# A change to a kernel

A Trainium2 kernel in raw Bass. Each change is traced through the code before it is run; then its result is given, and at the end why.

## The inputs

From the reference program:

~~~python
D_MODEL = 1024
BATCH = 1
SEQ = 256
DEPTH = 2
N_MIXERS = 4
N_MEM = 256
HEAD_DIM = 64
MEM_HEADS = 4
MEM_WIDTH = MEM_HEADS * HEAD_DIM
MLA_HEADS = 12
MLA_Q_LORA = 384
MLA_KV_LORA = 256
MLA_NOPE = 64
MLA_ROPE = 32
MLA_V = 64
ROPE_THETA = 10000.0
Q_BLOCK = 128
A_IN = MLA_Q_LORA + MLA_KV_LORA + MLA_ROPE + MEM_WIDTH
A_OUT = MLA_HEADS * MLA_V + MEM_WIDTH
DIL_GROUPS = ((128, 1), (512, 4), (2048, 16))
DIL_HEADS = 8
DIL_BLOCK = 64
DIL_QKV = len(DIL_GROUPS) * 3 * DIL_HEADS * HEAD_DIM
B_IN = DIL_QKV + MEM_WIDTH
B_OUT = DIL_HEADS * HEAD_DIM + MEM_WIDTH
ALIBI_MAX = 8.0
CONV_CH = 768
CONV_WIDTH = 31
C_IN = 2 * CONV_CH + MEM_WIDTH
C_OUT = CONV_CH + MEM_WIDTH
SC_CH = 768
SC_WIDTH = 3
D_IN = 3 * SC_CH + MEM_WIDTH
D_OUT = SC_CH + MEM_WIDTH
D_FF = 2816
EPS = 1e-6
NEG = -1e30
kernel_name = "hybrid_interleaved_mla_dilated_conformer_shortconv_encoder"
_drawn_inputs = setup_inputs
def setup_inputs(seed: int = 0) -> dict:
    key = jax.random.key(seed)
    ks = jax.random.split(key, 32)
    f32 = jnp.float32
    def w(k, shape, fan_in):
        return jax.random.normal(k, shape, f32) * fan_in ** -0.5
    def gain(k, shape):
        return 1.0 + 0.05 * jax.random.normal(k, shape, f32)
    na, nb_, nc, nd = _n_uses(0), _n_uses(1), _n_uses(2), _n_uses(3)
    offset = jax.random.randint(ks[2], (BATCH, 1), 0, 4096, dtype=jnp.int32)
    positions = offset + jnp.arange(SEQ, dtype=jnp.int32)[None, :]
    return {
        "x": jax.random.normal(ks[0], (BATCH, SEQ, D_MODEL), f32),
        "mem": jax.random.normal(ks[1], (BATCH, N_MEM, D_MODEL), f32),
        "positions": positions,
        "norm_g": gain(ks[3], (DEPTH, 7, D_MODEL)),
        "ffn_w_gate": w(ks[4], (DEPTH, 2, D_MODEL, D_FF), D_MODEL),
        "ffn_w_up": w(ks[5], (DEPTH, 2, D_MODEL, D_FF), D_MODEL),
        "ffn_w_down": w(ks[6], (DEPTH, 2, D_FF, D_MODEL), D_FF),
        "mem_w_kv": w(ks[7], (DEPTH, D_MODEL, 2 * MEM_WIDTH), D_MODEL),
        "a_w_in": w(ks[8], (na, D_MODEL, A_IN), D_MODEL),
        "a_q_norm": gain(ks[9], (na, MLA_Q_LORA)),
        "a_kv_norm": gain(ks[10], (na, MLA_KV_LORA)),
        "a_w_uq": w(ks[11], (na, MLA_Q_LORA, MLA_HEADS * (MLA_NOPE + MLA_ROPE)), MLA_Q_LORA),
        "a_w_ukv": w(ks[12], (na, MLA_KV_LORA, MLA_HEADS * (MLA_NOPE + MLA_V)), MLA_KV_LORA),
        "a_w_out": w(ks[13], (na, A_OUT, D_MODEL), A_OUT),
        "b_w_in": w(ks[14], (nb_, D_MODEL, B_IN), D_MODEL),
        "b_w_out": w(ks[15], (nb_, B_OUT, D_MODEL), B_OUT),
        "c_w_in": w(ks[16], (nc, D_MODEL, C_IN), D_MODEL),
        "c_conv_w": w(ks[17], (nc, CONV_WIDTH, CONV_CH), CONV_WIDTH),
        "c_conv_b": 0.02 * jax.random.normal(ks[18], (nc, CONV_CH), f32),
        "c_ln_g": gain(ks[19], (nc, CONV_CH)),
        "c_ln_b": 0.02 * jax.random.normal(ks[20], (nc, CONV_CH), f32),
        "c_w_out": w(ks[21], (nc, C_OUT, D_MODEL), C_OUT),
        "d_w_in": w(ks[22], (nd, D_MODEL, D_IN), D_MODEL),
        "d_conv_w": w(ks[23], (nd, SC_WIDTH, SC_CH), SC_WIDTH),
        "d_w_out": w(ks[24], (nd, D_OUT, D_MODEL), D_OUT),
    }
def setup_inputs(seed=0):
    import zlib
    import numpy as np
    out = dict(_drawn_inputs(seed))
    spreads = {}
    factors = {}
    for name, (base, spread) in spreads.items():
        noise = np.random.default_rng([zlib.crc32(name.encode()), seed]).standard_normal(out[name].shape)
        drawn = base * np.exp(spread * noise) if base else spread * noise
        out[name] = __import__('jax').numpy.asarray(drawn.astype(out[name].dtype))
    for name, factor in factors.items():
        out[name] = (out[name] * factor).astype(out[name].dtype)
    return out
~~~

## The kernel

This version passes the check below. Parts that the changes do not touch are left out, as marked.

~~~python
from contextlib import ExitStack
import numpy as np
import concourse.bass as bass
from concourse import mybir
F32 = mybir.dt.float32
F32R = mybir.dt.float32r
I32 = mybir.dt.int32
ALU = mybir.AluOpType
ACT = mybir.ActivationFunctionType
AX_X = mybir.AxisListType.X
P = 128
D = 1024
KT = D // P
SEQ = 256
NT = SEQ // P
NMEM = 256
# ... lines 17 to 19 left out
HD = 64
# ... lines 21 to 23 left out
QK = NOPE + ROPE
# ... lines 25 to 31 left out
RING = 3
LOOKAHEAD = 2
# ... lines 34 to 36 left out
FILLERS = (0, 2, 1, 1, 0, 0)
COUNTS = (FFN_PIECES, MIX0_PIECES, FFN_PIECES + 1, FFN_PIECES + 1, MIX1_PIECES, FFN_PIECES)
BASES = tuple(sum(COUNTS[:s]) for s in range(len(COUNTS)))
PIECES = sum(COUNTS)
FFNS = {0: 0, 2: 1, 3: 2, 5: 3}
# ... lines 42 to 47 stand in the diff
TP2 = float(np.float32(np.float64(2 * np.pi - TP1) // 2.0 ** -21 * 2.0 ** -21))
TP3 = float(2 * np.pi - TP1 - TP2)
ROUND = float(1.5 * 2 ** 23)
# ... lines 51 to 54 left out
          (0, 1, 0, 0), (1, 0, 1, 0), (0, 0, 1, 0), (0, 1, 0, 0), (0, 1, 0, 0), (0, 1, 0, 0),
          (0, 0, 1, 0), (0, 1, 0, 0), (0, 1, 0, 0), (0, 1, 0, 0), (0, 0, 0, 0), (0, 1, 1, 1)]
# ... lines 57 to 62 stand in the diff
G_KV = G_Q + QL // P
G_N = G_KV + KVL // P
def build(nc, x_in, mem_in, pos_in, stream, gcols, grows, consts, out):
    with ExitStack() as ctx:
# ... lines 67 to 74 left out
        work = sb("work", [P, NT, D])
        junk = sb("junk", [P, D])
        h_hi = sb("h_hi", [P, KT, SEQ], F32R)
        h_lo = sb("h_lo", [P, KT, SEQ], F32R)
        memT = sb("memT", [P, KT, NMEM])
        m_hi = sb("m_hi", [P, KT, NMEM], F32R)
        m_lo = sb("m_lo", [P, KT, NMEM], F32R)
        a_hi = sb("a_hi", [P, 4, SEQ], F32R)
        a_lo = sb("a_lo", [P, 4, SEQ], F32R)
        kmT = sb("kmT", [P, 2, NMEM])
        vm = sb("vm", [P, 2, MEM_HEADS * HD])
        qmT = sb("qmT", [P, 2, SEQ])
# ... lines 87 to 91 left out
        ang = sb("ang", [P, NT, 6, 16])
        cc = sb("cc", [P, NT, 32])
        ss = sb("ss", [P, NT, 32])
# ... lines 95 to 106 left out
        ps = ctx.enter_context(nc.psum_tensor("ps", [P, 8, 512], F32))
# ... lines 108 to 126 left out
        ident = cst[:, C_ID:C_ID + P]
# ... lines 128 to 132 left out
        ident_in, consts_in, gcol_in, mem_in_s, pos_s = (sem(n) for n in (
# ... lines 134 to 136 left out
        half_set, rope_step, rope_sin, rope_ready = (sem(n) for n in (
            "half_set", "rope_step", "rope_sin", "rope_ready"))
        ms_ready, ve_ready, rstd_ready = sem("ms_ready"), sem("ve_ready"), sem("rstd_ready")
        x_ready, xn_a, xn_d, xT_done, h_hi_ready, h_lo_ready = (sem(n) for n in (
            "x_ready", "xn_a", "xn_d", "xT_done", "h_hi_ready", "h_lo_ready"))
        y_done, yg_done = sem("y_done"), sem("yg_done")
        memn_ready, memT_done, memT_ready = sem("memn_ready"), sem("memT_done"), sem("memT_ready")
# ... lines 144 to 158 left out
        def gain(layer, r, kt):
            c = (layer * 7 + r) * KT + kt
            return gcol[:, c:c + 1]
# ... lines 162 to 169 left out
        for s in range(len(BASES)):
# ... lines 171 to 175 left out
            return rstd[:, k:k + 1], k + 1
        def parts_of(key):
            return 1 if key[0] in ("cq", "ckv") else 2
        def sums_before(k):
            return sum(parts_of(key) for key in SQUARES[:k])
        def y_of(s, t):
            return (y_done, s + 1) if t == 0 else (w_used, BASES[s] + COUNTS[s])
        def up_of(c):
            return (up_done, c // 2 + 1) if c % 2 == 0 else (w_used, BASES[1] + 7 + c // 2)
        def chunk(c):
# ... lines 186 to 194 left out
        def evacuated(k):
            count = sum(2 if STEPS1[i][0] == "qk" else 1 for i in range(k % 2, k + 1, 2))
            return (z1_a, z1_d)[k % 2], count
# ... lines 198 to 200 left out
        def _(sp):
            for t in range(NT):
                sp.dma_start(x[:, t, :], x_in[t]).then_inc(x_in_s[t], 16)
            sp.dma_start(cst[:, 0:P], consts[:, 0:P]).then_inc(ident_in, 16)
            sp.dma_start(gcol[:, :], gcols).then_inc(gcol_in, 16)
# ... lines 206 to 213 left out
            sp.wait_ge(xT_done, NT * KT // 2)
            for t in range(NT):
                sp.dma_start(work[:, t, :], mem_in[t]).then_inc(mem_in_s, 16)
            for s, base in enumerate(BASES):
                a = base + 6
                start = RING if s == 0 else BASES[s - 1] + 6
# ... lines 220 to 235 left out
            for t in range(NT):
                for b in range(2):
                    cols = slice(b * D // 2, (b + 1) * D // 2)
                    sp.wait_ge(x_ready, 2 * (NT * (len(BASES) - 1) + t) + b + 1)
                    sp.dma_start(out[t][:, cols], x[:, t, cols]).then_inc(out_done, 16)
            sp.wait_ge(out_done, 16 * NT * 2)
        @block.gpsimd
        def _(pool):
# ... lines 244 to 246 left out
            def link(ins):
                steps[0] += 1
                ins.then_inc(rope_step, 1)
                pool.wait_ge(rope_step, steps[0])
            def rotary_angles():
# ... lines 252 to 273 left out
                pool.wait_ge(rope_sin, 2)
                pool.tensor_copy(cc[:, :, 16:32], cc[:, :, 0:16]).then_inc(rope_ready, 1)
                pool.tensor_scalar(ss[:, :, 0:16], ss[:, :, 16:32], -1.0, None, ALU.mult).then_inc(rope_ready, 1)
# ... lines 277 to 298 left out
        def _(act):
            def mean_square(key, src, scale, half=0):
# ... lines 301 to 305 left out
                act.activation(junk[:, c:c + src.shape[-1]], src, ACT.Square, scale=scale,
                               accum_out=stat_ms[:, k, half:half + 1]).then_inc(ms_ready, 1)
            def normalise(s, t):
                r, ready = root_of(("x", s, t))
                act.wait_ge(rstd_ready, ready)
                act.activation(work[:, t, 0:D // 2], x[:, t, 0:D // 2], ACT.Copy, scale=r).then_inc(xn_a, 1)
            def split(n, slot, count, half=None):
                if half != 1:
                    act.wait_ge(w_landed[slot], 16 * count)
                    if not isinstance(n, int) or n >= RING:
                        act.wait_ge(w_used, n - (RING - 1))
                c = slice(0, PIECE) if half is None else slice(half * PIECE // 2, (half + 1) * PIECE // 2)
                act.activation(w_hi[:, slot, c], raw[:, slot, c],
                               ACT.Copy).then_inc(hi_ready, 2 if half is None else 1)
            def ahead(n, half=None):
                n += LOOKAHEAD
                if n < PIECES:
                    split(n, n % RING, n // RING + 1, half)
            def mean_square_x(s, t):
                for b in range(2):
                    if s == 0:
                        act.wait_ge(x_in_s[t], 16)
# ... lines 328 to 339 stand in the diff
                for t in range(NT):
                    act.wait_ge(*y_of(s, t))
                    for b in range(2):
                        if b:
# ... lines 344 to 358 stand in the diff
                    act.wait_ge(a_done, F - 1)
                act.activation(silu_g[:, f % 2, :], ps[:, GU_BANK[s] + f % 2, 0:SEQ], ACT.Silu).then_inc(silu_done, 1)
            def act_hi(F, f, slot, used):
                act.wait_ge(a_done, F + 1)
# ... lines 363 to 375 stand in the diff
                act.wait_ge(memT_ready, KT // 2)
                for kt in range(KT):
                    act.activation(m_hi[:, kt, :], memT[:, kt, :], ACT.Copy,
                                   scale=gain(layer, 6, kt)).then_inc(m_hi_ready, 1)
            def ffn(s):
                base, F0 = BASES[s] + FILLERS[s], FT * FFNS[s]
# ... lines 382 to 396 stand in the diff
                    r = (base - 1 + LOOKAHEAD) % RING
                    q = (base - 1 + LOOKAHEAD) // RING
                    act_hi(F - 1, 1, 1, None)
                    split(n + 2, r, c + q + 1)
                    silu(s, F, 0)
                    split(n + 3, (r + 1) % RING, c + q + 1 + (r + 1) // RING)
                    act_hi(F, 0, 0, n + 2)
# ... lines 404 to 409 stand in the diff
                n = base + 3 * last - 1
                act_hi(F0 + FT - 3, 1, 1, None)
                ahead(n)
                silu(s, F0 + FT - 2, 0)
                act_hi(F0 + FT - 2, 0, 2, None)
                ahead(n + 1)
                silu(s, F0 + FT - 1, 1)
                act_hi(F0 + FT - 1, 1, 3, None)
                ahead(n + 2)
                post_norm(s)
            unit = [0]
            def tick(s, count=1):
                u0, units = UNITS[s]
                for i in range(unit[0], unit[0] + count):
                    if 2 <= i < len(units) + 2:
                        kind, h, t = units[i - 2]
                        u = u0 + i - 2
                        n = 512 if kind == "dil" else SEQ
# ... lines 428 to 430 left out
                        act.activation(probT[:, i % 2, 0:n], ps[:, PT_BANK, 0:n],
                                       ACT.Copy).then_inc(pT_ready, 1)
                    if i < len(units):
                        kind, h, t = units[i]
                        u = u0 + i
                        n = 512 if kind == "dil" else SEQ
# ... lines 437 to 439 left out
                        src = sbias[:, i % 2, :] if kind == "dil" else ps[:, S_BANK + i % 2, 0:SEQ]
                        act.activation(prob[:, i % 2, 0:n], src, ACT.Exp, bias=neg_max[:, u:u + 1],
                                       accum_out=den[:, u:u + 1]).then_inc(p_done, 1)
                unit[0] += count
            def beside(s, n, ticks):
                ahead(n, 0)
                tick(s, ticks[0])
                ahead(n, 1)
                tick(s, sum(ticks[1:]))
            def out_hi(s, g):
# ... lines 450 to 452 left out
                act.activation(dst, ps[:, PT_BANK, :], ACT.Copy).then_inc(oh_hi, 1)
# ... lines 454 to 458 left out
            def mem_keys(s):
                act.wait_ge(w_used, BASES[s] + 1)
                act.activation(kmT[:, :, :].rearrange("p a b -> p (a b)"), ps[:, Y_BANK[s - 1], :],
                               ACT.Copy).then_inc(km_ready, 1)
            def mixer0():
# ... lines 464 to 472 left out
                act.activation(qmT[:, :, :].rearrange("p a b -> p (a b)"), ps[:, 4, :], ACT.Copy,
                               scale=HD ** -0.5).then_inc(qm_ready, 1)
                act.wait_ge(latT_done, 1)
                for c in range(5):
                    g = gcol[:, (G_Q + c):(G_Q + c + 1)]
                    act.activation(m_hi[:, c, :], ps[:, 5 + c // 2, c % 2 * SEQ:(c % 2 + 1) * SEQ], ACT.Copy,
                                   scale=g).then_inc(lat_hi, 1)
                def take(c):
# ... lines 481 to 486 left out
                    act.activation(tok[:, c % 4, :, 0:own].rearrange("p (b h) n -> p b h n", b=2),
                                   src[:, :, :, 0:own], ACT.Copy).then_inc(tok_a, 1)
                def turned(c):
# ... lines 490 to 492 left out
                    act.activation(dst.rearrange("p (b h) n -> p b h n", b=2),
                                   ps[0:QK, 2 * t:2 * t + 2, 0:3 * P].rearrange("p b (h n) -> p b h n", h=3),
                                   ACT.Copy, scale=QK ** -0.5 if is_q else 1.0).then_inc(tokT_a, 1)
                tick(s)
                for piece, ticks in enumerate(TICKS0):
# ... lines 498 to 507 left out
                mem_gain(1)
                out_his(s, base + 10, TICKS0_OUT)
                post_norm(s)
            def mixer1():
                s, base = 4, BASES[4]
                ahead(base)
                act.wait_ge(w_used, base + 1)
                act.activation(qmT[:, :, :].rearrange("p a b -> p (a b)"), ps[:, 0, :], ACT.Copy,
                               scale=HD ** -0.5).then_inc(qm_ready, 1)
                for j, (kind, g, p) in enumerate(STEPS1):
# ... lines 518 to 524 left out
                    if j % 2 == 0:
                        act.wait_ge(w_used, n + 1)
                        if kind == "qk":
                            act.activation(q1T[:, g, p, :], ps[:, b, 0:SEQ], ACT.Copy,
                                           scale=HD ** -0.5).then_inc(z1_a, 1)
                            act.activation(k1T[:, g, p, :], ps[:, b, SEQ:2 * SEQ], ACT.Copy).then_inc(z1_a, 1)
                        else:
                            dst, src = value_rows(kind, p, b)
                            act.activation(dst, src, ACT.Copy).then_inc(z1_a, 1)
                out_his(s, base + 19, TICKS1_OUT)
                post_norm(s)
# ... lines 536 to 550 stand in the diff
                elif s == 4:
                    mixer1()
                else:
                    ffn(s)
        @block.vector
        def _(dve):
            def split(n, slot, half=None):
                dve.wait_ge(hi_ready, 2 * n + (1 if half == 0 else 2))
                c = slice(0, PIECE) if half is None else slice(half * PIECE // 2, (half + 1) * PIECE // 2)
                dve.tensor_tensor(w_lo[:, slot, c], raw[:, slot, c], w_hi[:, slot, c].bitcast(F32),
                                  ALU.subtract).then_inc(lo_ready, 2 if half is None else 1)
            def ahead(n, half=None):
                n += LOOKAHEAD
                if n < PIECES:
                    split(n, n % RING, half)
            def normalise(s, t):
# ... lines 567 to 580 stand in the diff
                for t in range(NT):
                    r, ready = root_of(("y", s, t))
                    squared = sums_before(ready - 1)
                    dve.wait_ge(g_row_in, 16 * (s + 1))
                    for b in (1, 0):
                        half = slice(b * D // 2, (b + 1) * D // 2)
# ... lines 587 to 590 left out
                        dve.tensor_tensor(work[:, t, half], ps[:, Y_BANK[s] + 2 * t + b, :], g_row[:, half],
                                          ALU.mult).then_inc(yg_done, 1)
                    if s < 5 and t == NT - 1:
                        normalise(s + 1, 0)
                    dve.wait_ge(yg_done, 2 * (NT * s + t + 1))
                    dve.wait_ge(rstd_ready, ready)
                    for b in range(2):
                        half = slice(b * D // 2, (b + 1) * D // 2)
# ... lines 599 to 607 stand in the diff
                if not isinstance(F, int) or F >= 2:
                    dve.wait_ge(a_hi_ready, F - 1)
                dve.tensor_tensor(act_f[:, f % 2, :], silu_g[:, f % 2, :], ps[:, GU_BANK[s] + 2 + f % 2, 0:SEQ],
                                  ALU.mult).then_inc(a_done, 1)
            def act_lo(F, f, slot):
                dve.wait_ge(a_hi_ready, F + 1)
                dve.tensor_tensor(a_lo[:, slot, :], act_f[:, f % 2, :], a_hi[:, slot, :].bitcast(F32),
                                  ALU.subtract).then_inc(a_lo_ready, 1)
            def mem_norm():
                for t in range(NT):
                    r, ready = root_of(("mem", 0, t))
                    dve.wait_ge(rstd_ready, ready)
                    dve.tensor_scalar(work[:, t, :], work[:, t, :], r, None,
                                      ALU.mult).then_inc(memn_ready, 1)
            def mem_gain(layer):
                for kt in range(KT):
                    dve.wait_ge(m_hi_ready, KT * layer + kt + 1)
                    dve.scalar_tensor_tensor(m_lo[:, kt, :], memT[:, kt, :], gain(layer, 6, kt),
                                             m_hi[:, kt, :].bitcast(F32), ALU.mult,
                                             ALU.subtract).then_inc(m_lo_ready, 1)
            def ffn(s):
                base, F0 = BASES[s] + FILLERS[s], FT * FFNS[s]
                ahead(base)
                act_mul(s, F0, 0, base)
                if s == 0:
                    mem_norm()
# ... lines 634 to 641 stand in the diff
                    r = (base - 1 + LOOKAHEAD) % RING
                    act_lo(F - 1, 1, 1)
                    split(n + 2, r)
                    act_mul(s, F, 0, n)
                    split(n + 3, (r + 1) % RING)
                    act_lo(F, 0, 0)
# ... lines 648 to 653 stand in the diff
                n = base + 3 * last - 1
                act_lo(F0 + FT - 3, 1, 1)
                ahead(n)
                act_mul(s, F0 + FT - 2, 0, n)
                act_lo(F0 + FT - 2, 0, 2)
                ahead(n + 1)
                act_mul(s, F0 + FT - 1, 1, n + 1)
                act_lo(F0 + FT - 1, 1, 3)
                ahead(n + 2)
                post_norm(s)
            def mem_values(s):
                n, b = (BASES[1] + 2, 1) if s == 1 else (BASES[3] + 1, Y_BANK[2])
# ... lines 666 to 668 left out
            def tick(s, count=1):
                u0, units = UNITS[s]
                for i in range(unit[0], unit[0] + count):
                    if i < len(units):
# ... lines 673 to 675 left out
                        src = ps[:, S_BANK + i % 2, 0:SEQ]
                        if kind == "dil":
                            if i >= 2:
                                dve.wait_ge(p_done, u - 1)
                            dve.scalar_tensor_tensor(sbias[:, i % 2, :], dist[:, t, :], -(ALIBI_STEP ** (h + 1)),
                                                     ps[:, S_BANK + i % 2, :], ALU.mult, ALU.add).then_inc(sb_done, 1)
# ... lines 682 to 685 left out
                    if 3 <= i < len(units) + 3:
# ... lines 687 to 691 left out
                        dve.tensor_scalar(work[:, t, c:c + HD], ps[:, O_BANK, 0:HD], rden[:, u:u + 1], None,
                                          ALU.mult).then_inc(o_ready, 1)
# ... lines 694 to 704 left out
            def out_lo(s, g):
# ... lines 706 to 709 left out
                dve.tensor_tensor(lo, ps[:, PT_BANK, :], hi.bitcast(F32), ALU.subtract).then_inc(oh_lo, 1)
# ... lines 711 to 715 left out
            def rotate(dst, src, temp, cos, sin, done, temps):
                lo, hi = slice(0, 16), slice(16, 32)
                dve.tensor_tensor(temp[0], src, cos, ALU.mult).then_inc(temps, 1)
                dve.tensor_tensor(temp[1][:, :, lo], src[:, :, hi], sin[:, :, lo], ALU.mult).then_inc(temps, 1)
                dve.tensor_tensor(temp[1][:, :, hi], src[:, :, lo], sin[:, :, hi], ALU.mult).then_inc(temps, 1)
# ... lines 721 to 724 left out
            def mixer0():
# ... lines 726 to 730 left out
                for t in range(NT):
                    for kind, a, n, bank in (("cq", 0, QL, 2), ("ckv", QL, KVL, 0)):
                        r, ready = root_of((kind, 1, t))
                        dve.wait_ge(rstd_ready, ready)
                        dve.tensor_scalar(zc[:, t, a:a + n], ps[:, bank + t, 0:n], r, None,
                                          ALU.mult).then_inc(lat_ready, 1)
# ... lines 737 to 740 left out
                for c in range(5):
                    dve.wait_ge(lat_hi, min(c // 2 * 2 + 2, 5))
                    dve.scalar_tensor_tensor(m_lo[:, c, :], ps[:, 5 + c // 2, c % 2 * SEQ:(c % 2 + 1) * SEQ],
                                             gcol[:, G_Q + c:G_Q + c + 1], m_hi[:, c, :].bitcast(F32), ALU.mult,
                                             ALU.subtract).then_inc(lat_lo, 1)
# ... lines 746 to 759 left out
                def turned(c):
# ... lines 761 to 763 left out
                    dve.tensor_scalar(dst.rearrange("p (b h) n -> p b h n", b=2),
                                      ps[0:QK, 2 * t:2 * t + 2, 0:3 * P].rearrange("p b (h n) -> p b h n", h=3),
                                      QK ** -0.5 if is_q else 1.0, None, ALU.mult).then_inc(tokT_d, 1)
                tick(s)
                for piece, ticks in enumerate(TICKS0):
# ... lines 769 to 777 left out
                mem_gain(1)
                out_los(s, base + 10, TICKS0_OUT)
                post_norm(s)
            def mixer1():
                s, base = 4, BASES[4]
                ahead(base)
                for j, (kind, g, p) in enumerate(STEPS1):
# ... lines 785 to 791 left out
                    if j % 2 == 1:
                        dve.wait_ge(w_used, n + 1)
                        if kind == "qk":
                            dve.tensor_scalar(q1T[:, g, p, :], ps[:, b, 0:SEQ], HD ** -0.5, None,
                                              ALU.mult).then_inc(z1_d, 1)
                            dve.tensor_copy(k1T[:, g, p, :], ps[:, b, SEQ:2 * SEQ]).then_inc(z1_d, 1)
                        else:
                            dst, src = value_rows(kind, p, b)
                            dve.tensor_copy(dst, src).then_inc(z1_d, 1)
                out_los(s, base + 19, TICKS1_OUT)
# ... lines 802 to 815 stand in the diff
                elif s == 4:
                    mixer1()
# ... lines 818 to 820 left out
        def _(pe):
            def arrived(n):
                pe.wait_ge(lo_ready, 2 * n + 2)
            def triple(out_ap, st_hi, st_lo, mv_hi, mv_lo, start, stop):
                pe.matmul(out_ap, st_hi, mv_hi, start=start, stop=False)
                pe.matmul(out_ap, st_hi, mv_lo, start=False, stop=False)
# ... lines 827 to 844 stand in the diff
                    pe.wait_ge(a_done, F - 1)
                for half in range(2):
                    wh, wl = (w[:, slot, half * 1024:(half + 1) * 1024].rearrange("p (k n) -> p k n", k=KT)
# ... lines 848 to 854 stand in the diff
            def quarter(s, slot, src_hi, src_lo, row, j, t, first, last):
                sh, sl = src_hi[:, row, t * P:(t + 1) * P], src_lo[:, row, t * P:(t + 1) * P]
                for k, (st, w) in enumerate(((sh, w_hi), (sh, w_lo), (sl, w_hi))):
                    for half in range(2):
                        c = j * 1024 + half * 512
                        ins = pe.matmul(ps[:, Y_BANK[s] + 2 * t + half, :], st, w[:, slot, c:c + 512],
                                        start=first and k == 0, stop=last and k == 2)
                return ins
            def mem_transposes():
                pe.wait_ge(memn_ready, NT)
                for kt in range(KT):
                    for t in range(NT):
                        c = kt % 2 * NMEM + t * P
                        last = pe.transpose(ps[:, kt // 2, c:c + P], work[:, t, kt * P:(kt + 1) * P], ident)
                last.then_inc(memT_done, 1)
# ... lines 870 to 882 stand in the diff
                    r = (base - 1) % RING
                    gate_up(s, F, 0, n, r)
# ... lines 885 to 912 left out
            def columns(slot, out_ap, src_hi, src_lo):
                wh, wl = weights(slot)
                for m in range(2):
                    for kt in range(KT):
                        last = triple(out_ap[:, m * SEQ:(m + 1) * SEQ], wh[:, kt, m * P:(m + 1) * P],
                                      wl[:, kt, m * P:(m + 1) * P], src_hi[:, kt, :], src_lo[:, kt, :],
                                      kt == 0, kt == KT - 1)
                        if kt == KT // 2 - 1:
                            yield
                    if m == 1:
                        last.then_inc(w_used, 1)
                    yield
            def rows(slot, outs, width, src_hi, src_lo):
                wh, wl = weights(slot)
                for t in range(NT):
                    for kt in range(KT):
                        last = triple(outs[t], src_hi[:, kt, t * P:(t + 1) * P], src_lo[:, kt, t * P:(t + 1) * P],
                                      wh[:, kt, 0:width], wl[:, kt, 0:width], kt == 0, kt == KT - 1)
                        if kt == KT // 2 - 1:
                            yield
                    if t == NT - 1:
                        last.then_inc(w_used, 1)
                    yield
# ... lines 936 to 952 stand in the diff
                u0, units = UNITS[s]
                for i in range(unit[0], unit[0] + count):
                    if i < len(units):
                        kind, h, t = units[i]
                        tok_cols = slice(t * P, (t + 1) * P)
# ... lines 958 to 960 left out
                        if kind == "mla":
# ... lines 962 to 964 left out
                            last = pe.matmul(bank[:, 0:SEQ], qT[0:QK, h, tok_cols], kT[0:QK, h, :],
                                             start=True, stop=True)
                        else:
                            pr = slice(h % 2 * HD, (h % 2 + 1) * HD)
                            if kind == "mem":
                                last = pe.matmul(bank[:, 0:SEQ], qmT[pr, h // 2, tok_cols], kmT[pr, h // 2, :],
                                                 start=True, stop=True)
                            else:
# ... lines 973 to 975 left out
                                pe.matmul(bank[:, 0:SEQ], q1T[pr, 0, h // 2, tok_cols], k1T[pr, 0, h // 2, :],
                                          start=True, stop=True)
                                for g in (1, 2):
                                    last = pe.matmul(bank[:, SEQ + (g - 1) * P:SEQ + g * P],
# ... lines 980 to 982 left out
                    if 2 <= i < len(units) + 2:
# ... lines 984 to 988 left out
                        for c in range(4 if kind == "dil" else 2):
                            last = pe.transpose(ps[:, PT_BANK, c * P:(c + 1) * P],
                                                prob[:, j % 2, c * P:(c + 1) * P], ident)
                        last.then_inc(pT_done, 1)
                        pt_free[0] = (pT_ready, u0 + j + 1)
                    if 3 <= i < len(units) + 3:
# ... lines 995 to 1005 left out
                        elif kind == "mla":
# ... lines 1007 to 1009 left out
                        for c, v in enumerate(vals):
# ... lines 1011 to 1013 left out
                unit[0] += count
            def turn_out(s, g):
# ... lines 1016 to 1018 left out
                for k in range(2):
                    for t in range(NT):
                        c = k * SEQ + t * P
                        last = pe.transpose(ps[:, PT_BANK, c:c + P],
                                            work[:, t, (k0 + k) * P:(k0 + k + 1) * P], ident)
                last.then_inc(oT_done, 1)
                pt_free[0] = (oh_lo, g + 1 + (4 if s == 4 else 0))
            def project(s, n0, ticks):
                groups = len(ticks)
                src_hi, src_lo = (h_hi, h_lo) if s == 1 else (m_hi, m_lo)
                for g in range(groups):
                    arrived(n0 + g)
                    pe.wait_ge(oh_lo, g + 1 + (4 if s == 4 else 0))
                    for q in range(4):
# ... lines 1033 to 1038 left out
                            last.then_inc(w_used, 1)
                        tick(s, ticks[g][q])
                        if q == 2 and g < groups - 1:
# ... lines 1042 to 1048 stand in the diff
                run(rows((base + 3) % RING, [ps[:, 2 + t, 256:256 + P + ROPE] for t in range(NT)], P + ROPE,
                         h_hi, h_lo))
# ... lines 1051 to 1053 left out
                run(rows((base + 4) % RING, [ps[:, t, 0:256] for t in range(NT)], 256, h_hi, h_lo))
                arrived(base + 5)
                run(columns((base + 5) % RING, ps[:, 4, :], h_hi, h_lo))
                for t in range(NT):
                    pe.wait_ge(lat_ready, 2 * t + 2)
                    for c in range(5):
                        last = pe.transpose(ps[:, 5 + c // 2, c % 2 * SEQ + t * P:c % 2 * SEQ + (t + 1) * P],
                                            zc[:, t, c * P:(c + 1) * P], ident)
# ... lines 1062 to 1066 left out
                def turn(c):
# ... lines 1068 to 1072 left out
                    for h in range(6):
                        last = pe.transpose(ps[0:QK, 2 * t + h // 3, h % 3 * P:(h % 3 + 1) * P],
                                            tok[:, c % 4, h, :], ident)
                    last.then_inc(tokT_done, 1)
                for piece in range(4):
                    n = base + 6 + piece
                    arrived(n)
                    kts, k0, width = (3, 0, 3 * QK) if piece % 2 == 0 else (2, 3, 3 * 2 * HD)
                    for t in range(NT):
# ... lines 1082 to 1086 left out
                        for b in range(2):
                            if t or b:
                                tick(s, TICKS0[piece][2 * t + b - 1])
                            for k in range(kts):
                                o = k * 2 * width + b * width
                                last = triple(ps[:, 2 * t + b, 0:width], m_hi[:, k0 + k, t * P:(t + 1) * P],
                                              m_lo[:, k0 + k, t * P:(t + 1) * P], w_hi[:, n % RING, o:o + width],
                                              w_lo[:, n % RING, o:o + width], k == 0, k == kts - 1)
# ... lines 1095 to 1100 left out
                        turn_out(s, 0)
                    tick(s, TICKS0[piece][5])
# ... lines 1103 to 1109 stand in the diff
                    n, b = base + 1 + k, (1 + k) % 4
                    arrived(n)
# ... lines 1112 to 1117 left out
                    if kind == "qk":
                        product = columns(n % RING, ps[:, b, :], h_hi, h_lo)
                    else:
                        product = rows(n % RING, [ps[:, b, t * 256:(t + 1) * 256] for t in range(NT)], 256,
                                       h_hi, h_lo)
                    for q, _ in enumerate(product):
# ... lines 1124 to 1129 left out
            for s in range(6):
                unit[0] = 0
                if s in (1, 2):
# ... lines 1133 to 1139 stand in the diff
                elif s == 4:
                    mixer1()
                else:
                    ffn(s)
ROPE_STEPS = 1 + NT + 5 + 12 + 1 + 4
def _token_order():
    return np.arange(SEQ).reshape(SEQ // CLASSES, CLASSES).T.reshape(-1)
def _constants():
# ... lines 1148 to 1150 left out
    for g, (window, dil) in enumerate(GROUPS):
# ... lines 1152 to 1154 left out
    rows = []
    for t in range(NT):
        own = slice(t * P, (t + 1) * P)
        assert all((table[g][own, :P * NT].min(1) < MASKED).all() for g in range(3))
        rows.append(np.concatenate([table[0][own, :], table[1][own, own], table[2][own, own]], axis=1))
    dist = np.stack(rows, 1).reshape(P, -1)
    inv = np.float32(10000.0) ** (-np.arange(16, dtype=np.float32) / np.float32(16))
    return np.concatenate([np.eye(P), dist, np.broadcast_to(inv, (P, 16))], axis=1).astype(np.float32)
def _by_columns(w, cols):
    w = w[:, cols]
# ... lines 1165 to 1172 left out
def _stream(a):
    pieces = []
    def ffn(l, i):
        wg, wu, wd = a["ffn_w_gate"][l, i], a["ffn_w_up"][l, i], a["ffn_w_down"][l, i]
        def gate_up(f):
            cols = slice(f * P, (f + 1) * P)
# ... lines 1179 to 1194 left out
        for kt in (n, *range(0, n, 2)):
# ... lines 1196 to 1217 left out
    def cols(g, which, p, pairs=1):
# ... lines 1219 to 1258 left out
~~~

## The check

Each version is built for the chip and then run in the instruction-level simulator with its race detector on. The run must end, and the outputs must be finite and agree with the reference within bounds. A version can fail by a data race, a semaphore race, a deadlock, NaN or inf, wrong values, a read of memory that it has not written, or a refusal by the build. The simulator fills memory that was never written with NaN and refuses most reads of bytes that still belong to an earlier tile. The race detector takes semaphore waits and drains, with what follows from them, as order. Queue order serves between TensorE's matmuls and transposes, except in the row-tile case below; on another engine it does not order a compute instruction's write after an earlier compute instruction's read, whatever the distance. It also counts as data races, when nothing orders them, two engines on one PSUM bank and 32-partition quadrant, reads included; two matmuls from different row tiles of one tiling mode into one bank and quadrant; and two Pool instructions in which different Q7 cores both read or both write the same 16 partitions, the cores being counted from each operand's start partition. A wait on an engine's compute instruction covers its earlier compute instructions. Most reads of SBUF or PSUM bytes last written under another tensor's name are refused, padding included.

## Change 1, to the kernel above

~~~diff
--- before.py
+++ after.py
@@ -42,6 +42,7 @@
 Y_BANK = (0, 0, 4, 0, 0, 4)
 X_BANK = (0, 4, 4, 0, 4, 4)
 GU_BANK = {0: 4, 2: 0, 3: 4, 5: 0}
+EARLY = (True, False, True, True, True, True)
 S_BANK, PT_BANK, O_BANK = 4, 6, 7
 HALF_PI = float(np.pi / 2)
 TP1 = float(np.float32(6.28125))
@@ -57,6 +58,7 @@
 TICKS1_OUT = [(1, 1, 1, 1), (0, 0, 0, 0), (0, 0, 0, 0)]
 TICKS0 = [(1, 1, 1, 1, 0, 0), (1, 0, 1, 0, 1, 0), (0, 1, 1, 1, 1, 2), (1, 1, 1, 1, 1, 1)]
 TICKS0_OUT = [(1, 1, 1, 1), (1, 1, 1, 2), (2, 2, 2, 0), (0, 0, 0, 0)]
+FRONT, BACK = range(KT // 2), range(KT // 2, KT)
 C_ID, C_DIST, C_INV = 0, P, P + 2 * 512
 C_N = C_INV + 16
 G_Q = 2 * 7 * KT
@@ -328,12 +330,11 @@
                     else:
                         act.wait_ge(x_ready, 2 * (NT * (s - 1) + t) + b + 1)
                     mean_square(("x", s, t), x[:, t, b * D // 2:(b + 1) * D // 2], 1.0 / 32, b)
-            def pre_norm(s):
-                if s == 0:
-                    act.wait_ge(gcol_in, 16)
-                for kt in range(KT):
-                    act.wait_ge(xT_done, KT // 2 * (NT * s + 1) + kt // 2 + 1)
-                    act.activation(h_hi[:, kt, :], ps[:, X_BANK[s] + kt // 2, kt % 2 * SEQ:(kt % 2 + 1) * SEQ],
+            def pre_norm(s, t, kts=range(KT)):
+                for kt in kts:
+                    act.wait_ge(xT_done, KT // 2 * (NT * s + t) + kt // 2 + 1)
+                    c = kt % 2 * SEQ + t * P
+                    act.activation(h_hi[:, kt, t * P:(t + 1) * P], ps[:, X_BANK[s] + kt // 2, c:c + P],
                                    ACT.Copy, scale=gain(s // 3, 2 * (s % 3), kt)).then_inc(h_hi_ready, 1)
             def post_norm(s):
                 last = BASES[s] + COUNTS[s] - 1
@@ -344,15 +345,26 @@
                             act.wait_ge(yg_done, 2 * (NT * s + t) + 1)
                         mean_square(("y", s, t), ps[:, Y_BANK[s] + 2 * t + b, :],
                                     (2.0 if s in FFNS else 1.0) / 32, b)
+                    if s == 5:
+                        continue
+                    early = EARLY[s + 1]
                     if t == NT - 1:
-                        if s < 5:
-                            normalise(s + 1, 0)
-                        ahead(last, 0)
-                    if s < 5:
-                        mean_square_x(s + 1, t)
-                if s < 5:
-                    ahead(last, 1)
-                    normalise(s + 1, NT - 1)
+                        normalise(s + 1, 0)
+                        if not early or FILLERS[s + 1]:
+                            ahead(last, 0)
+                        if early:
+                            pre_norm(s + 1, 0, FRONT)
+                    mean_square_x(s + 1, t)
+                    if t == NT - 1:
+                        if early:
+                            pre_norm(s + 1, 0, BACK)
+                        else:
+                            ahead(last, 1)
+                        normalise(s + 1, t)
+                        if not early:
+                            pre_norm(s + 1, 0)
+                        elif FILLERS[s + 1]:
+                            ahead(last, 1)
             def silu(s, F, f):
                 act.wait_ge(g_done, F + 1)
                 if not isinstance(F, int) or F >= 2:
@@ -363,13 +375,14 @@
                 if used is not None:
                     act.wait_ge(w_used, used)
                 act.activation(a_hi[:, slot, :], act_f[:, f % 2, :], ACT.Copy).then_inc(a_hi_ready, 1)
-            def mem_norm():
+            def mem_squares():
                 act.wait_ge(mem_in_s, 16 * NT)
                 for t in range(NT):
                     for b in range(2):
                         mean_square(("mem", 0, t), work[:, t, b * D // 2:(b + 1) * D // 2], 1.0 / 32, b)
+            def mem_turned():
+                act.wait_ge(memT_done, 1)
                 for b in range(KT // 2):
-                    act.wait_ge(memT_done, 1)
                     act.activation(memT[:, 2 * b:2 * b + 2, :].rearrange("p a b -> p (a b)"), ps[:, b, :],
                                    ACT.Copy).then_inc(memT_ready, 1)
             def mem_gain(layer):
@@ -382,15 +395,12 @@
                 ahead(base)
                 silu(s, F0, 0)
                 if s == 0:
-                    mem_norm()
+                    mem_squares()
                 act_hi(F0, 0, 0, None)
                 ahead(base + 1)
                 silu(s, F0 + 1, 1)
                 if s == 0:
-                    mem_gain(0)
-                    act.wait_ge(rope_step, ROPE_STEPS)
-                    act.activation(ss[:, :, 16:32], ang[:, :, 0, :], ACT.Sin).then_inc(rope_sin, 1)
-                    act.activation(cc[:, :, 0:16], ang[:, :, 5, :], ACT.Sin).then_inc(rope_sin, 1)
+                    mem_turned()
                 def period(c):
                     n = base + 3 * c - 1
                     F = F0 + 2 * c
@@ -404,6 +414,11 @@
                     split(n + 4, (r + 2) % RING, c + q + 1 + (r + 2) // RING)
                     silu(s, F + 1, 1)
                 period(1)
+                if s == 0:
+                    mem_gain(0)
+                    act.wait_ge(rope_step, ROPE_STEPS)
+                    act.activation(ss[:, :, 16:32], ang[:, :, 0, :], ACT.Sin).then_inc(rope_sin, 1)
+                    act.activation(cc[:, :, 0:16], ang[:, :, 5, :], ACT.Sin).then_inc(rope_sin, 1)
                 last = FT // 2 - 1
                 with act.Fori(2, last) as c:
                     period(c)
@@ -536,15 +551,19 @@
             for t in range(NT):
                 mean_square_x(0, t)
                 normalise(0, t)
-            for n in range(LOOKAHEAD):
-                split(n, n, 1)
+            act.wait_ge(gcol_in, 16)
+            pre_norm(0, 0)
+            split(0, 0, 1)
             for s in range(6):
-                if FILLERS[s] and s != 3:
+                if FILLERS[s]:
                     ahead(BASES[s])
-                    mem_keys(s)
-                elif s == 3:
-                    ahead(BASES[s])
-                pre_norm(s)
+                    if s != 3:
+                        mem_keys(s)
+                pre_norm(s, NT - 1)
+                if s == 0:
+                    split(1, 1, 1)
+                elif EARLY[s] and not FILLERS[s]:
+                    ahead(BASES[s] - 1)
                 unit[0] = 0
                 if s == 1:
                     mixer0()
@@ -567,14 +586,13 @@
                 r, ready = root_of(("x", s, t))
                 dve.wait_ge(rstd_ready, ready)
                 dve.tensor_scalar(work[:, t, D // 2:], x[:, t, D // 2:], r, None, ALU.mult).then_inc(xn_d, 1)
-            def pre_norm(s):
-                if s == 0:
-                    dve.wait_ge(gcol_in, 16)
-                for kt in range(KT):
-                    dve.wait_ge(h_hi_ready, KT * s + kt // 2 * 2 + 2)
-                    dve.scalar_tensor_tensor(h_lo[:, kt, :],
-                                             ps[:, X_BANK[s] + kt // 2, kt % 2 * SEQ:(kt % 2 + 1) * SEQ],
-                                             gain(s // 3, 2 * (s % 3), kt), h_hi[:, kt, :].bitcast(F32),
+            def pre_norm(s, t, kts=range(KT)):
+                for kt in kts:
+                    dve.wait_ge(h_hi_ready, KT * (NT * s + t) + kt // 2 * 2 + 2)
+                    c = kt % 2 * SEQ + t * P
+                    cols = slice(t * P, (t + 1) * P)
+                    dve.scalar_tensor_tensor(h_lo[:, kt, cols], ps[:, X_BANK[s] + kt // 2, c:c + P],
+                                             gain(s // 3, 2 * (s % 3), kt), h_hi[:, kt, cols].bitcast(F32),
                                              ALU.mult, ALU.subtract).then_inc(h_lo_ready, 1)
             def post_norm(s):
                 last = BASES[s] + COUNTS[s] - 1
@@ -599,9 +617,18 @@
                         dve.scalar_tensor_tensor(x[:, t, half], work[:, t, half], r,
                                                  x[:, t, half], ALU.mult, ALU.add).then_inc(x_ready, 1)
                 if s < 5:
-                    ahead(last, 0)
+                    early = EARLY[s + 1]
+                    if not early or FILLERS[s + 1]:
+                        ahead(last, 0)
+                    if early:
+                        pre_norm(s + 1, 0, FRONT)
                     normalise(s + 1, NT - 1)
-                    ahead(last, 1)
+                    if early:
+                        pre_norm(s + 1, 0, BACK)
+                    if not early or FILLERS[s + 1]:
+                        ahead(last, 1)
+                    if not early:
+                        pre_norm(s + 1, 0)
             def act_mul(s, F, f, n):
                 dve.wait_ge(silu_done, F + 1)
                 dve.wait_ge(w_used, n + 1)
@@ -634,8 +661,6 @@
                 act_lo(F0, 0, 0)
                 ahead(base + 1)
                 act_mul(s, F0 + 1, 1, base + 1)
-                if s == 0:
-                    mem_gain(0)
                 def period(c):
                     n = base + 3 * c - 1
                     F = F0 + 2 * c
@@ -648,6 +673,8 @@
                     split(n + 4, (r + 2) % RING)
                     act_mul(s, F + 1, 1, n + 2)
                 period(1)
+                if s == 0:
+                    mem_gain(0)
                 last = FT // 2 - 1
                 with dve.Fori(2, last) as c:
                     period(c)
@@ -802,14 +829,19 @@
                 post_norm(s)
             for t in range(NT):
                 normalise(0, t)
-            for n in range(LOOKAHEAD):
-                split(n, n)
+            dve.wait_ge(gcol_in, 16)
+            pre_norm(0, 0)
+            split(0, 0)
             for s in range(6):
                 if FILLERS[s]:
                     ahead(BASES[s])
                     if s == 3:
                         mem_values(s)
-                pre_norm(s)
+                pre_norm(s, NT - 1)
+                if s == 0:
+                    split(1, 1)
+                elif EARLY[s] and not FILLERS[s]:
+                    ahead(BASES[s] - 1)
                 unit[0] = 0
                 if s == 1:
                     mixer0()
@@ -827,18 +859,18 @@
                 return pe.matmul(out_ap, st_lo, mv_hi, start=False, stop=stop)
             def weights(slot):
                 return (w[:, slot, :].rearrange("p (k n) -> p k n", k=KT) for w in (w_hi, w_lo))
-            def pre_norm(s):
-                if s == 0:
-                    pe.wait_ge(ident_in, 16)
-                for t in range(NT):
-                    for kt in range(KT):
-                        if kt % (KT // 2) == 0:
-                            pe.wait_ge((xn_a, xn_d)[kt // (KT // 2)], NT * s + t + 1)
-                        c = kt % 2 * SEQ + t * P
-                        last = pe.transpose(ps[:, X_BANK[s] + kt // 2, c:c + P],
-                                            work[:, t, kt * P:(kt + 1) * P], ident)
-                        if kt % 2:
-                            last.then_inc(xT_done, 1)
+            def pre_norm(s, t):
+                for kt in range(KT):
+                    if kt % (KT // 2) == 0:
+                        pe.wait_ge((xn_a, xn_d)[kt // (KT // 2)], NT * s + t + 1)
+                    if kt % 2 == 0 and t:
+                        if EARLY[s]:
+                            pe.wait_ge(h_lo_ready, KT * NT * s + kt + 2)
+                    c = kt % 2 * SEQ + t * P
+                    last = pe.transpose(ps[:, X_BANK[s] + kt // 2, c:c + P],
+                                        work[:, t, kt * P:(kt + 1) * P], ident)
+                    if kt % 2:
+                        last.then_inc(xT_done, 1)
             def gate_up(s, F, f, n, slot, first=False):
                 arrived(n)
                 if not isinstance(F, int) or F >= 2:
@@ -848,7 +880,7 @@
                               for w in (w_hi, w_lo))
                     for kt in range(KT):
                         if first and half == 0:
-                            pe.wait_ge(h_lo_ready, KT * s + kt + 1)
+                            pe.wait_ge(h_lo_ready, KT * (NT * s + 1) + kt + 1)
                         last = triple(ps[:, GU_BANK[s] + 2 * half + f % 2, 0:SEQ], wh[:, kt, :], wl[:, kt, :],
                                       h_hi[:, kt, :], h_lo[:, kt, :], kt == 0, kt == KT - 1)
                     last.then_inc((g_done, w_used)[half], 1)
@@ -870,13 +902,13 @@
             def ffn(s):
                 base, F0 = BASES[s] + FILLERS[s], FT * FFNS[s]
                 gate_up(s, F0, 0, base, base % RING, first=True)
-                if s == 0:
-                    mem_transposes()
                 if s == 2:
                     pe.wait_ge(km_ready, 2)
                 if s == 3:
                     pe.wait_ge(vm_ready, 2)
                 gate_up(s, F0 + 1, 1, base + 1, (base + 1) % RING)
+                if s == 0:
+                    mem_transposes()
                 def period(c, first=False):
                     n = base + 3 * c - 1
                     F = F0 + 2 * c
@@ -936,17 +968,25 @@
             def run(product):
                 for _ in product:
                     pass
+            def filler(s, product):
+                for q, _ in enumerate(product):
+                    if q == 1 and EARLY[s]:
+                        pre_norm(s, 0)
             def memory_keys(s):
                 arrived(BASES[s])
                 pe.wait_ge(m_lo_ready, KT * (2 if s > 1 else 1))
                 pe.wait_ge(yg_done, 2 * NT * (s - 1) + 2)
-                run(columns(BASES[s] % RING, ps[:, Y_BANK[s - 1], :], m_hi, m_lo))
+                filler(s, columns(BASES[s] % RING, ps[:, Y_BANK[s - 1], :], m_hi, m_lo))
             def memory_values(s):
                 n, b = (BASES[1] + 1, 1) if s == 1 else (BASES[3], Y_BANK[2])
                 arrived(n)
                 if s == 3:
                     pe.wait_ge(yg_done, 2 * NT * (s - 1) + 2)
-                run(rows(n % RING, [ps[:, b, t * 256:(t + 1) * 256] for t in range(2)], 256, m_hi, m_lo))
+                product = rows(n % RING, [ps[:, b, t * 256:(t + 1) * 256] for t in range(2)], 256, m_hi, m_lo)
+                if s == 3:
+                    filler(s, product)
+                else:
+                    run(product)
             unit = [0]
             pt_free = [None]
             def tick(s, count=1):
@@ -1042,7 +1082,7 @@
                             turn_out(s, g + 1)
             def mixer0():
                 s, base = 1, BASES[1]
-                pe.wait_ge(h_lo_ready, KT * (s + 1))
+                pe.wait_ge(h_lo_ready, KT * NT * (s + 1))
                 arrived(base + 2)
                 run(rows((base + 2) % RING, [ps[:, 2 + t, 0:256] for t in range(NT)], 256, h_hi, h_lo))
                 arrived(base + 3)
@@ -1103,7 +1143,7 @@
                 project(s, base + 10, TICKS0_OUT)
             def mixer1():
                 s, base = 4, BASES[4]
-                pe.wait_ge(h_lo_ready, KT * (s + 1))
+                pe.wait_ge(h_lo_ready, KT * NT * (s + 1))
                 arrived(base)
                 run(columns(base % RING, ps[:, 0, :], h_hi, h_lo))
                 for k, (kind, g, p) in enumerate(STEPS1):
@@ -1133,7 +1173,11 @@
                     memory_keys(s)
                 if s == 3:
                     memory_values(s)
-                pre_norm(s)
+                if s == 0:
+                    pe.wait_ge(ident_in, 16)
+                if not (FILLERS[s] and EARLY[s]):
+                    pre_norm(s, 0)
+                pre_norm(s, NT - 1)
                 if s == 1:
                     memory_values(s)
                     mixer0()
~~~

### Trace

1. Hunks in order.
- `EARLY` is added, with stage 1 False; `FRONT`/`BACK` are the kt ranges 0..3 and 4..7.
- ACT `pre_norm(s, t, kts)` now handles one 128-token half: a read of `ps` banks X_BANK[s]+kt//2, a write of `h_hi[:, kt, t*P:(t+1)*P]`, 16 `h_hi_ready` increments per stage.
- ACT `post_norm` interleaves `normalise`, `ahead`, `pre_norm(s+1, 0)`.
- `mem_norm` on ACT becomes `mem_squares` and `mem_turned`; `mem_gain(0)` and the Sin calls move after `period(1)`.
- The ACT driver does `pre_norm(0, 0)`, `split(0,0,1)`, then `pre_norm(s, 1)`, then `split(1,1,1)` or `ahead(BASES[s]-1)`.
- DVE mirrors all this with `h_lo` and `h_lo_ready`.
- PE `pre_norm(s, t)` transposes one half, with a `h_lo_ready` wait under `EARLY[s]`; `gate_up` and both mixers take new counts; `mem_transposes` moves after the second `gate_up`; `filler` slips `pre_norm(s, 0)` into the memory product.

2. Counts. `xT_done` gains 4 per half, so stage s half t ends at 4*(2s+t)+4. ACT waits `KT // 2 * (NT * s + t) + kt // 2 + 1`: s=0,t=0 gives 1..4; s=1,t=0 gives 9..12; s=5,t=1 gives 45..48. All agree with the increments. `h_hi_ready` is 8 per half; DVE waits 8*(2s+t)+2,2,4,4,...,8, so DVE enters a bank only after both of ACT's reads of it. `gate_up` waits 8*(2s+1)+kt+1, up to 16(s+1); mixer0 waits 32 and mixer1 waits 80, the full totals after stages 1 and 4. These counts close.

3. Stage 0 start. Can PE, ACT and DVE block each other? ACT runs both `normalise(0, t)`, then `pre_norm(0, 0)` needing `xT_done` 1..4; DVE normalises both halves, then needs `h_hi_ready` 2. PE does half 0 with `xn_a`/`xn_d` at 1, then half 1 waits `h_lo_ready` at kt+2 = 2, 4, 6, 8, all given by DVE's half 0. No cycle. Banks: PE writes bank 0 at half 1 only after `h_lo_ready` is 2, which follows DVE's kt=0,1 reads, which follow ACT's. Ordered.

4. Stage 0 splits. `split(0,0,1)` gives `hi_ready` 2, `split(1,1,1)` gives 4, `ahead(0)` in `ffn` gives piece 2. DVE has the same order and waits 2, 4, 6. PE's first `gate_up` needs piece 0 only. Closed.

5. Memory path. ACT: `silu(F0)`, `mem_squares`, `act_hi`, `ahead(1)`, `silu(F0+1)`, `mem_turned` waiting `memT_done`. PE: two `gate_up`, then `mem_transposes` waiting `memn_ready` 2. DVE `mem_norm` follows `act_mul(F0)` and needs the mem statistics, issued by ACT before. PE's second `gate_up` needs piece 1, which is split before. No cycle. The transposes write banks 0..3, where `h_lo` reads took place; the first `gate_up` waited `h_lo_ready` 16, so those are finished. The wait of the later down product on `memT_ready` would stand in left-out lines 885 to 912; nothing is concluded from them. `mem_gain(0)` after `period(1)` keeps ACT before DVE through `m_hi_ready`.

6. Post-norm of an early stage, s=1 into 2. ACT: `normalise(2,0)`, `ahead(last,0)`, `pre_norm(2,0,FRONT)`, `mean_square_x(2,1)`, BACK, `normalise(2,1)`, `ahead(last,1)`. DVE: x updates for half 1, `ahead(last,0)`, FRONT, `normalise(2,1)`, BACK. FRONT needs PE's half 0, run in `filler` at q==1, after `arrived(BASES[2])` and `yg_done` 6. Piece BASES[2] = last+1 was split before `ahead(last)`. ACT's `mean_square_x` needs x updates that DVE issues before FRONT. DVE's `normalise(2,1)` needs a root from squares that ACT issues after its FRONT, and ACT's FRONT does not depend on DVE's. No cycle. Half 1 in PE then waits `h_lo_ready` 32+2 = 34, so bank 4 is free of half 0 readers.
Are `h_hi` columns of the old stage still in use? ACT has waited `y_of(1, 1)`, i.e. `w_used` of the final piece, so the stage's matmuls are complete.

7. Stages 3, 4, 5. Stage 3: X banks 0..3, memory values in bank 4, disjoint. Stages 4 and 5: X banks 4..7, EARLY True, half 1 guarded at 66.. and 82... Stage 5 keys go to bank 0, disjoint. The deferred `ahead(BASES[s]-1)` for stage 4 splits piece last+2, in the same order on both engines.

8. Stage 1, the one with `EARLY[1]` False. ACT in `post_norm(0)`, t=1: `normalise(1, 0)`, `ahead(last, 0)`, `mean_square_x(1, 1)`, `ahead(last, 1)`, `normalise(s + 1, t)` = `normalise(1, 1)`, and only then `if not early: pre_norm(s + 1, 0)`. PE: `memory_keys(1)`, where `filler` does nothing extra, then `pre_norm(1, 0)` and `pre_norm(1, 1)` back to back.
What holds PE's half 1 at kt=0, writing bank 4 columns 128..255? `pe.wait_ge(xn_a, NT*1+1+1)` = 4, met by ACT's `normalise(1, 1)`. The next guard sits under `if EARLY[s]:` and is skipped. ACT's half 0 read of bank 4 columns 0..127 waits `xT_done` 9, met by PE's half 0, before PE's half 1. So the ACT read and the PE write each follow their own predecessor and neither follows the other.

9. Could another wait order them? For kt=4..7 PE waits `xn_d` 4, from DVE's `normalise(1, 1)`, which DVE issues before `pre_norm(1, 0)`; it covers no `h_lo` read. ACT's half 0 wait never asks for `xT_done` 13 or more, so it does not put PE's half 1 first. `memory_keys` comes before half 0 and its waits are on older events. The next wait on `h_lo_ready` is 32 in mixer0, after all transposes. DVE's half 0 reads of banks 4..7 are equally unordered with PE's half 1 writes. The columns differ, but the Trainium skill page on PSUM says a collision goes by bank and 32-partition quadrant, not by address. Both accesses cover all 128 partitions. The old code avoided this because ACT waited on the half 1 `xT_done` counts, after which both halves of that bank were written.

10. Forecast. Stage 0 shows no stop, no wrong count and no unwritten read, so the run should reach stage 1. There PE's transposes of half 1 into banks 4..7 have no order against ACT's and DVE's reads of half 0. The missing order is independent of the schedule. The expected first failure is a PSUM bank race between PE and ACT or DVE at the entry to mixer0. The left-out lines could hide something earlier, but none of the printed lines points to it.

Verdict before the run: it fails with a data race (chance of passing: 4 in 100).

### Result

The version failed with a data race.

~~~text
PsumBankConflict: PSUM bank conflict (core 0): PE WRITE(ps) and the earlier Activation READ(ps) both use PSUM bank 4, partitions 0-31, and nothing orders them: the earlier instruction is Activation instruction #132 and engine PE is only synchronized with Activation instructions through #130.
Prior Instruction I-754 : ACT Activation wait:S[xT_done]>=9 out=[dt.float32r@h_hi_set+256:[[2048, 128], [1, 128]]] in=[dt.float32@ps_set+2304:[[4096, 128], [1, 128]], 0, dt.float32@gcol_set+17:[[117, 128], [1, 1]], 0] func=ActivationFunctionType.Copy  update:S[h_hi_ready]++1
Current Instruction I-4060 :  PE Matmult wait:S[xn_a]>=4 out=[dt.float32@ps_set+2176:[[4096, 128], [1, 128]]] in=[dt.float32@cst_set:[[1168, 128], [1, 128]], dt.float32@work_set+1024:[[2048, 128], [1, 128]]] start_tensor_calc=True stop_tensor_calc=True is_transpose=True tile_size=(128, 128) tile_position=(0, 0) 
~~~

## Trying a fix

Steps 8 and 9 found it: Activation #132 reads bank 4 after `xT_done` 9, and PE's half 1 write waits only `xn_a` 4. The repair makes PE wait for `h_lo_ready` 18, 20, 22, 24 also where `EARLY[1]` is False.

~~~diff
--- before.py
+++ after.py
@@ -865,6 +865,5 @@
                         pe.wait_ge((xn_a, xn_d)[kt // (KT // 2)], NT * s + t + 1)
                     if kt % 2 == 0 and t:
-                        if EARLY[s]:
-                            pe.wait_ge(h_lo_ready, KT * NT * s + kt + 2)
+                        pe.wait_ge(h_lo_ready, KT * NT * s + kt + 2)
                     c = kt % 2 * SEQ + t * P
                     last = pe.transpose(ps[:, X_BANK[s] + kt // 2, c:c + P],
~~~

At stage 1 PE now enters each bank for half 1 after DVE's two half 0 reads, which follow ACT's two. DVE and ACT reach `pre_norm(1, 0)` needing only PE's half 0, so no cycle arises; the other stages keep their waits. The remaining risk is a fault in later stages that the first one hid, perhaps around left-out bank uses in the mixers or the memory path. Chance of passing: 85 in 100.

The patched version passed the check.

The run confirms that the added wait removes the race and brings no deadlock and no wrong values; the patched version was not run on a chip. It cures the fault bank by bank and keeps the change. It gives up stage 1's freedom to turn half 1 into a bank while half 0 is still being read from that bank. Making ACT's half 0 reads wait for the half 1 counts of `xT_done` would not be enough by itself: ACT's half 1 reads would still have no order against DVE's half 0 reads of the same bank, which the patch orders through PE's wait.

## Why change 1 failed

Two engines may not touch one PSUM bank and 32-partition quadrant at once, whatever the columns; this is the PSUM page's rule, and the check applies it. Before the change ACT waited at stage 1 for `xT_done` 13 to 16, when both halves of each bank were written, and DVE followed ACT.

On a chip, overlap raises `PSUM_COLLISION` and can give wrong read data, by the skill page; not run.

The trace in hindsight. The forecast was right, and steps 8 and 9 decided it. Step 7 is false in "Stage 5 keys go to bank 0": `FILLERS[5]` is 0, and PE calls `memory_keys` only for stages 1 and 2, so stage 5 has no keys. Step 5 left the `memT_ready` wait open because of left-out lines; the failing run reached PE's stage 1 transposes with no report from stage 0, and the patched version, which keeps that move, shows that the check accepts it. Step 9's DVE reads are the same fault, and the patch orders them too.

To carry over. When a PSUM pass is split into halves that share a bank and 32-partition quadrant, check under every setting of the mode flag that the second half's writer waits for the first half's readers, or that the readers wait for both writes. Readers on two engines need an order between them too.
